# A change to a kernel

A Trainium2 kernel in Tile. Each change is traced through the code before it is run; then its result is given, and at the end why.

## The inputs

From the reference program:

~~~python
D_MODEL = 1024
BATCH = 1
SEQ = 1024
DEPTH = 2
N_MIXERS = 2
N_A_LAYERS = (DEPTH + 1) // 2
N_B_LAYERS = DEPTH // 2
CHUNK = 128
GATE_WIDTH = D_MODEL
GATE_GROUPS = 8
GATE_GROUP_DIM = GATE_WIDTH // GATE_GROUPS
WINDOW_DILATIONS = ((128, 1), (512, 4), (2048, 16))
N_DIL_GROUPS = len(WINDOW_DILATIONS)
ATT_HEADS = 8
HEAD_DIM = 64
ATT_WIDTH = ATT_HEADS * HEAD_DIM
N_BUCKETS = 32
MAX_EXACT = N_BUCKETS // 2
REL_MAX_DISTANCE = max(w for w, _ in WINDOW_DILATIONS)
D_FF = 4 * D_MODEL
EPS = 1e-6
NEG_INF = -1e30
kernel_name = "interleaved_gmlp_dilated_attention_trunk"
_drawn_inputs = setup_inputs
def setup_inputs(seed: int = 0) -> dict:
    key = jax.random.key(seed)
    ks = jax.random.split(key, 16)
    f32 = jnp.float32
    nrm = lambda k, shape, s: jax.random.normal(k, shape, f32) * s
    qkv_cols = 3 * N_DIL_GROUPS * ATT_HEADS * HEAD_DIM
    return {
        "x": jax.random.normal(ks[0], (BATCH, SEQ, D_MODEL), f32),
        "mix_norm_g": 1.0 + nrm(ks[1], (DEPTH, D_MODEL), 0.05),
        "mlp_norm_g": 1.0 + nrm(ks[2], (DEPTH, D_MODEL), 0.05),
        "final_norm_g": 1.0 + nrm(ks[3], (D_MODEL,), 0.05),
        "a_w_in": nrm(ks[4], (N_A_LAYERS, D_MODEL, 2 * GATE_WIDTH), D_MODEL ** -0.5),
        "a_ln_g": 1.0 + nrm(ks[5], (N_A_LAYERS, GATE_WIDTH), 0.05),
        "a_ln_b": nrm(ks[6], (N_A_LAYERS, GATE_WIDTH), 0.02),
        "a_w_s": nrm(ks[7], (N_A_LAYERS, GATE_GROUPS, CHUNK, CHUNK), CHUNK ** -0.5),
        "a_b_s": 1.0 + nrm(ks[8], (N_A_LAYERS, GATE_GROUPS, CHUNK), 0.1),
        "a_w_out": nrm(ks[9], (N_A_LAYERS, GATE_WIDTH, D_MODEL), GATE_WIDTH ** -0.5),
        "b_w_qkv": nrm(ks[10], (N_B_LAYERS, D_MODEL, qkv_cols), D_MODEL ** -0.5),
        "b_w_out": nrm(ks[11], (N_B_LAYERS, ATT_WIDTH, D_MODEL), ATT_WIDTH ** -0.5),
        "rel_bias": nrm(ks[12], (N_BUCKETS, N_DIL_GROUPS * ATT_HEADS), 0.5),
        "w_up": nrm(ks[13], (DEPTH, D_MODEL, D_FF), D_MODEL ** -0.5),
        "w_down": nrm(ks[14], (DEPTH, D_FF, D_MODEL), D_FF ** -0.5),
    }
def setup_inputs(seed=0):
    import zlib
    import numpy as np
    out = dict(_drawn_inputs(seed))
    spreads = {}
    factors = {'a_ln_g': 2.7, 'a_ln_b': 6.621}
    for name, (base, spread) in spreads.items():
        noise = np.random.default_rng([zlib.crc32(name.encode()), seed]).standard_normal(out[name].shape)
        drawn = base * np.exp(spread * noise) if base else spread * noise
        out[name] = __import__('jax').numpy.asarray(drawn.astype(out[name].dtype))
    for name, factor in factors.items():
        out[name] = (out[name] * factor).astype(out[name].dtype)
    return out
~~~

## The kernel

This version passes the check below. Parts that the changes do not touch are left out, as marked.

~~~python
from contextlib import ExitStack
import numpy as np
import concourse.bass as bass
import concourse.tile as tile
from concourse import mybir
from concourse._compat import with_exitstack
from concourse.masks import make_identity
F32 = mybir.dt.float32
F32R = mybir.dt.float32r
AF = mybir.ActivationFunctionType
ALU = mybir.AluOpType
PSUM = bass.MemoryType.PSUM
DRAM = bass.MemoryType.DRAM
P = 128
D = 1024
S = 1024
HALF = 512
KT = D // P
EPS = 1e-6
NEG = 1e30
BIG = 3.0e38
DIL = (1, 4, 16)
VEC = 384
def half(s):
    return slice(s * HALF, (s + 1) * HALF)
def blk(b, n=1):
    return slice(b * P, (b + n) * P)
class Event:
    def __init__(self):
        self.t = None
class Flow:
    def __init__(self):
        self.t, self.side = 0.0, []
    def add(self, gen, after=0.0):
        self.side.append([gen, (None, self.t + after)])
    def pe(self, ns):
        self.t += ns
    def ready(self, s):
        ev, at = s[1]
        if ev is None:
            return at
        return None if ev.t is None else ev.t + at
    def step(self, s):
        try:
            w = next(s[0])
            s[1] = (w[0], w[1]) if isinstance(w, tuple) else (None, self.t + w)
        except StopIteration:
            self.side.remove(s)
    def pump(self):
        while True:
            for s in self.side:
                at = self.ready(s)
                if at is not None and at <= self.t:
                    self.step(s)
                    break
            else:
                return
    def run(self, ns):
        self.t += ns
        self.pump()
    def until(self, there):
        while not there():
            at = [a for a in (self.ready(s) for s in self.side) if a is not None]
            self.t = max(self.t, min(at))
            self.pump()
    def drain(self):
        while self.side:
            at = [a for a in (self.ready(s) for s in self.side) if a is not None]
            self.t = max(self.t, min(at))
            self.pump()
ORDER = (1, 2, 0)
COL = 0.422
TRANSPOSE = 115.0
PRIO = 60
MMB = 3
NT = 11
LAT = dict(sum=2600.0, rms=2600.0, tile=1600.0, gate=8500.0, soft=4700.0, turn=4200.0, fe=1300.0, v=2000.0, qk=4000.0, merge=2600.0, out=700.0, fex=3.0, ve=1600.0)
@with_exitstack
def trunk(ctx: ExitStack, tc: tile.TileContext, xT, w_u, w_v, w_o, w_s, b_s, w_qkv, w_bo, rel,
          w_up, w_dn, w_dl, vecs, onehot, outT):
    nc = tc.nc
    flow = Flow()
    const = ctx.enter_context(tc.tile_pool(name="const", bufs=1))
    slots = ctx.enter_context(tc.tile_pool(name="slots", bufs=38))
    wpool = ctx.enter_context(tc.tile_pool(name="wpool", bufs=8))
    tpool = ctx.enter_context(tc.tile_pool(name="tpool", bufs=8))
    small = ctx.enter_context(tc.tile_pool(name="small", bufs=4))
    psm = ctx.enter_context(tc.tile_pool(name="psm", bufs=MMB, space=PSUM))
    psa = ctx.enter_context(tc.tile_pool(name="psa", bufs=8 - MMB, space=PSUM))
    dram = ctx.enter_context(tc.tile_pool(name="dram", bufs=2, space=DRAM))
    ctx.enter_context(tc.manual_schedule(engines={mybir.EngineType.PE}))
    def temp():
        return tpool.tile([P, HALF], F32, tag="t", name="t", bufs=NT)
    def spare():
        return tpool.tile([P, HALF], F32, tag="b", name="b", bufs=2)
    def rtemp():
        return tpool.tile([P, HALF], F32R, tag="t", name="tr", bufs=NT)
    def slot(shape=(P, S), dtype=F32, name="s"):
        return slots.tile(list(shape), dtype, tag="s", name=name)
    class Pair:
        def __init__(self, t):
            self.hi, self.lo = t[:, 0, :], t[:, 1, :]
        def split(self, src):
            n = src.shape[1]
            split(self.hi[:, 0:n], self.lo[:, 0:n], src)
            return self
        def both(self):
            return self.hi, self.lo
    def pair(name="y"):
        return Pair(slot((P, 2, HALF), F32R, name))
    def wpair(name="wp"):
        return Pair(wpool.tile([P, 2, HALF], F32R, tag="w", name=name))
    def raw():
        return tpool.tile([P, HALF], F32, tag="r", name="r", bufs=4)
    def load(src, t=None):
        src, n = src if isinstance(src, list) else [src], 0
        t = raw() if t is None else t
        for x in src:
            nc.sync.dma_start(t[:, n:n + x.shape[1]], x)
            n += x.shape[1]
        return t[:, 0:n]
    def mm_bank():
        return psm.tile([P, HALF], F32, tag="mm", name="mm")
    def at_bank():
        return psa.tile([P, HALF], F32, tag="at", name="at")
    def matmul(out, lhsT, rhs, passes=1, **kw):
        nc.tensor.matmul(out, lhsT, rhs, **kw)
        n = 1
        for d in rhs.shape[1:]:
            n *= d
        flow.pe(max(n, 64) * COL * passes)
    def transpose(out, src):
        nc.tensor.transpose(out, src, ident)
        flow.pe(TRANSPOSE)
    vec = const.tile([P, 7, KT], F32, name="vec")
    nc.scalar.dma_start(vec, vecs)
    ident = const.tile([P, P], F32, name="ident")
    make_identity(nc, ident)
    ones = const.tile([P, P], F32, name="ones")
    nc.vector.memset(ones, 1.0)
    scalars = small.tile([P, 2], F32, name="scalars", bufs=1)
# ... lines 142 to 144 left out
    h = [slot(name=f"h{k}") for k in range(KT)]
    def split(hi, lo, src):
        nc.scalar.activation(hi, src, AF.Copy)
        nc.vector.tensor_tensor(lo, src, hi.bitcast(F32), op=ALU.subtract)
    def weight(src, place=None):
        place = place or (lambda name: wpool.tile([P, D], F32R, tag="w", name=name))
        lo, hi = place("wlo"), place("whi")
        for i in range(2):
            split(hi[:, half(i)], lo[:, half(i)], load(src[:, half(i)]))
        return hi, lo
    def mm(bank, w, cols, x, ks=None):
        hi, lo = w
        n = len(cols)
        for k in range(n) if ks is None else ks:
            c = cols[k]
            flow.until(lambda: len(x) > k)
            matmul(bank, hi[:, c], x[k][0], start=(k == 0), stop=False)
            matmul(bank, hi[:, c], x[k][1], start=False, stop=False)
            matmul(bank, lo[:, c], x[k][0], start=False, stop=(k == n - 1))
            flow.pump()
    KCOLS = [blk(k) for k in range(KT)]
    def rsqrt(src, scale, out=None):
        n = src.shape[1]
        sd = small.tile([P, n], F32, tag="sd", name="sd")
        nc.scalar.activation(sd, src, AF.Sqrt, bias=eps, scale=scale)
        v = small.tile([P, n], F32, tag="rv", name="rv")
        nc.vector.tensor_scalar(v, src, scale, EPS, op0=ALU.mult, op1=ALU.add)
        r = small.tile([P, n], F32, tag="rr", name="rr")
        nc.vector.reciprocal(r, sd)
        a = small.tile([P, n], F32, tag="ra", name="ra")
        nc.vector.tensor_tensor(a, r, v, op=ALU.mult)
        nc.vector.scalar_tensor_tensor(a, a, -0.5, r, op0=ALU.mult, op1=ALU.mult)
        q = small.tile([P, n], F32, tag="rq", name="rq") if out is None else out
        nc.vector.scalar_tensor_tensor(q, a, 1.5, r, op0=ALU.add, op1=ALU.mult)
        return q
    class Square:
        def __init__(self, cols, two=False):
            self.cols, self.acc, self.two = cols, None, two
            self.n = cols.stop - cols.start
        def add(self, k):
            sq = temp()[:, 0:self.n]
            nc.scalar.activation(sq, h[k][:, self.cols], AF.Square)
            if k == 0:
                self.acc = sq
                self.parts = [sq]
            elif self.two and k in (1, KT - 1):
                self.parts.append(sq)
            elif self.two and k % 2:
                nc.vector.tensor_tensor(self.parts[1], self.parts[1], sq, op=ALU.add)
            elif k < KT - 1:
                nc.gpsimd.tensor_tensor(self.acc, self.acc, sq, op=ALU.add)
            elif self.n < HALF:
                self.parts.append(sq)
            else:
                nc.vector.tensor_tensor(self.acc, self.acc, sq, op=ALU.add)
        def rms(self, out=None):
            ps = at_bank()
            nb = self.n // P
            for b in range(nb):
                for i, x in enumerate(self.parts):
                    matmul(ps[:, b:b + 1], x[:, blk(b)], ones[:, 0:1], passes=2, start=(i == 0),
                           stop=(i == len(self.parts) - 1))
            with tc.high_priority(offset=PRIO):
                return rsqrt(ps[:, 0:nb], 1.0 / D, out)
    class Direct(Square):
        def __init__(self, cols):
            super().__init__(cols)
            self.parts, self.ps = [], [at_bank() for _ in range(self.n // P)]
        def add(self, k):
            sq = temp()[:, 0:self.n]
            nc.scalar.activation(sq, h[k][:, self.cols], AF.Square)
            self.parts.append(sq)
            if k > 1:
                self.sum(k - 2)
        def sum(self, k):
            for b, ps in enumerate(self.ps):
                matmul(ps[:, 0:1], self.parts[k][:, blk(b)], ones[:, 0:1], passes=2, start=k == 0, stop=k == KT - 1)
        def rms(self, out=None):
            for k in range(KT - 2, KT):
                self.sum(k)
            with tc.high_priority(offset=PRIO):
                v = temp()[:, 0:len(self.ps)]
                for b, ps in enumerate(self.ps):
                    nc.vector.tensor_copy(v[:, b:b + 1], ps[:, 0:1])
                return rsqrt(v, 1.0 / D, out)
    def spread(r):
        pb = at_bank()
        for b in range(r.shape[1]):
            transpose(pb[:, blk(b)], r[:, b:b + 1].to_broadcast([P, P]))
        return pb
    def normed(sq, gi, out):
        r = sq.rms()
        yield LAT["rms"]
        pb = spread(r)
        for k in range(KT):
            t = temp()
            nc.vector.scalar_tensor_tensor(t, h[k][:, sq.cols], vec[:, gi, k:k + 1], pb, op0=ALU.mult, op1=ALU.mult)
            hi, lo = pair().both()
            split(hi, lo, t)
            yield LAT["tile"]
            out.append((hi, lo))
    def start_norm(sq, gi):
        out = []
        flow.add(normed(sq, gi, out), LAT["sum"])
        return out
    def add_h(o, cols, ps):
        x = h[o][:, cols]
        nc.vector.tensor_tensor(x, x, ps, op=ALU.add)
    LAG = 3
    def lagged(n, load, w, cols, out, ys):
        lag = len(w)
        for s in range(2):
            b = [at_bank() if s or m >= MMB else mm_bank() for m in range(lag)]
            for k in range(len(cols)):
                for m in range(lag):
                    mm(b[m], w[m], cols, ys[s], (k,))
                    if k == len(cols) - 1:
                        out(m, s, b[m])
        for m in range(lag, n):
            both(load(m), cols, ys, lambda s, b: out(m, s, b))
    def both(w, cols, ys, out):
        for s in range(2):
            b = mm_bank()
            mm(b, w, cols, ys[s])
            out(s, b)
    SEVEN = (5, 6, 1, 7, 3, 2, 4)
    def three(bank, w, c, x, start, stop, own=slice(0, HALF), **kw):
        matmul(bank, w.hi[:, c], x.hi[:, own], start=start, stop=False, **kw)
        matmul(bank, w.hi[:, c], x.lo[:, own], start=False, stop=False, **kw)
        matmul(bank, w.lo[:, c], x.hi[:, own], start=False, stop=stop, **kw)
    def product(bank, w, xs, more=False):
        for k, x in enumerate(xs):
            three(bank, w, blk(k), x, not more and k == 0, k == len(xs) - 1, skip_group_check=True)
            flow.pump()
    def mixed():
        got = []
        def one():
            if not got:
                two = slot((P, 2, HALF), F32, "r2")
                got.extend([raw(), two[:, 1, :], raw(), two[:, 0, :]])
            return got.pop()
        return one
    class Weights:
        def __init__(self, src, own=None, place=None, late=(2, 5, 6, 7, 3)):
            self.own, self.place, self.late = own or raw, place or wpair, late
            self.w = {}
            self.r = {ij: load(src(*ij), self.own()) for ij in ((1, 0), (1, 1), (0, 0), (0, 1))}
        def __getitem__(self, p):
            return self.w[p]
        def split(self, p, src):
            self.w[p] = self.place().split(src)
        def steps(self):
            r, tt = self.r, nc.gpsimd.tensor_tensor
            self.split(4, r[1, 1])
            r3 = temp()[:, 0:r[0, 0].shape[1]]
            tt(r3, r[0, 0], r[1, 0], op=ALU.subtract)
            tt(r[1, 0], r[1, 0], r[1, 1], op=ALU.add)
            tt(r[1, 1], r[1, 0], r[0, 0], op=ALU.subtract)
            yield
            self.split(1, r[0, 0])
            tt(r[0, 0], r[0, 1], r[1, 1], op=ALU.subtract)
            yield
            src = {2: r[0, 1], 5: r[1, 0], 6: r[1, 1], 7: r3, 3: r[0, 0]}
            for p in self.late:
                self.split(p, src[p])
                yield
    FIRST = (3, 6, 2, 7, 5)
    def ahead(w):
        it = w.steps() if w else iter(())
        return lambda: next(it, None)
    def plain(src):
        w = {}
        for j in range(2):
            for i in range(2):
                w[i, j] = wpair().split(load(src(i, j)))
        return w
    def up(layer, q):
        return lambda i, j: w_up[layer, q, i, j]
    def classical(x, first, s, banks):
        for n, (j, k) in enumerate((j, k) for j in range(2) for k in range(4)):
            xs = x.blocks[j, s]
            flow.until(lambda: len(xs) > k)
            for t, b in enumerate(banks):
                three(b, first[t // 2][t % 2, j], blk(k), xs[k], n == 0, n == 7)
                flow.pump()
    class Terms:
        def __init__(self):
            self.blocks = {(j, s): [] for j in range(2) for s in range(2)}
            self.t = {1: self.blocks[0, 0], 2: self.blocks[1, 0], 3: self.blocks[1, 1], 4: [], 5: [], 6: [], 7: []}
            self.kept, self.formed = [], False
        def first(self, sq, gi):
            r = sq.rms()
            yield LAT["rms"]
            pb = spread(r)
            for k in range(KT):
                if k < 4:
                    self.kept.append(slot((P, 2, HALF), F32, "keep"))
                y = self.kept[k % 4][:, k // 4, :]
                nc.vector.scalar_tensor_tensor(y, h[k][:, sq.cols], vec[:, gi, k:k + 1], pb, op0=ALU.mult, op1=ALU.mult)
                x = pair().split(y)
                yield LAT["tile"]
                self.blocks[k // 4, 0].append(x)
                if k >= 4:
                    nc.gpsimd.tensor_tensor(y, y, self.kept[k % 4][:, 0, :], op=ALU.subtract)
        def second(self, sq, gi, then=None):
            r = sq.rms()
            yield 2 * LAT["rms"]
            pb = spread(r)
            raws = [slot((P, 2, HALF), F32, "raws") for _ in range(4)]
            for j in range(2):
                for k in range(4):
                    o, y = 4 * j + k, raws[k][:, j, :]
                    nc.vector.scalar_tensor_tensor(y, h[o][:, sq.cols], vec[:, gi, o:o + 1], pb, op0=ALU.mult, op1=ALU.mult)
                    x = pair().split(y)
                    yield LAT["tile"]
                    self.blocks[j, 1].append(x)
            if then:
                then()
            tt, sums = nc.vector.tensor_tensor, []
            for k in range(5):
                if k < 4:
                    z, y0, t1, t2 = raws[k], self.kept[k][:, 0, :], temp(), temp()
                    tt(t1, z[:, 0, :], y0, op=ALU.subtract)
                    tt(t2, z[:, 1, :], t1, op=ALU.subtract)
                    sums.append((t1, t2))
                if k:
                    for p, t in zip((5, 6), sums[k - 1]):
                        self.t[p].append(pair(f"t{p}").split(t))
                yield LAT["tile"]
            for z, y in zip(raws, self.kept):
                nc.gpsimd.tensor_tensor(y[:, 0, :], z[:, 1, :], z[:, 0, :], op=ALU.subtract)
                nc.gpsimd.tensor_tensor(y[:, 1, :], y[:, 1, :], y[:, 0, :], op=ALU.subtract)
            self.formed = True
        def rest(self):
            flow.until(lambda: self.formed)
            for k, x in enumerate(self.kept):
                t3, t4 = x[:, 0, :], x[:, 1, :]
                if k == 3:
                    t4 = temp()
                    nc.gpsimd.tensor_copy(t4, x[:, 1, :])
                self.t[7].append(pair("t3").split(t3))
                self.t[4].append(pair("t4").split(t4))
    def start_terms(sq, s, gi, terms, *then):
        flow.add((terms.second if s else terms.first)(sq, gi, *then), (1 + s) * LAT["sum"])
    vg = {}
    wsh = slot((P, 8, P), F32R, "wsh")
    wsl = slot((P, 8, P), F32R, "wsl")
    rb = slot((P, 8, P), F32, "rb")
    rsb = slot(name="rsb")
    rs = const.tile([P, 8], F32, name="rs")
    ys = [[], []]
    sq = [Square(half(0)), Square(half(1))]
    def load_x(s, k):
        nc.sync.dma_start(h[k][:, half(s)], xT[k * P:(k + 1) * P, half(s)])
    def scaled(s, k):
        x, g = h[k][:, half(s)], vec[:, 0, k:k + 1]
        hi, lo = pair().both()
        if (s, k) == (0, 0):
            nc.vector.tensor_scalar(hi, x, g, None, op0=ALU.mult)
        else:
            nc.scalar.activation(hi, x, AF.Copy, scale=g)
        nc.vector.scalar_tensor_tensor(lo, x, g, hi.bitcast(F32), op0=ALU.mult, op1=ALU.subtract)
        ys[s].append((hi, lo))
        sq[s].add(k)
    def spread_rms(s):
        pb = spread(rs[:, 4 * s:4 * s + 4])
        nc.scalar.activation(rsb[:, half(s)], pb, AF.Copy)
        yield 0
    def gate_weights():
        for i in range(2):
            wsr = temp()
            w3 = wsr.rearrange("p (g t) -> p g t", g=4)
            nc.scalar.dma_start(w3, w_s[:, 4 * i:4 * i + 4, :])
            nc.gpsimd.affine_select(w3, w3, pattern=[[0, 4], [1, P]], compare_op=ALU.is_ge, fill=0.0,
                                    base=0, channel_multiplier=-1)
            split(wsh[:, 4 * i:4 * i + 4, :], wsl[:, 4 * i:4 * i + 4, :], w3)
            bs = temp()
            nc.scalar.dma_start(bs, b_s[:, i * HALF:(i + 1) * HALF].partition_broadcast(P))
            yield 6000
            ps = at_bank()
            matmul(ps, ones, wsr, passes=4, start=True, stop=True)
            for g in range(4):
                m = 4 * i + g
                nc.vector.scalar_tensor_tensor(rb[:, m, :], ps[:, blk(g)], vec[:, 6, m:m + 1],
                                               bs[:, blk(g)], op0=ALU.mult, op1=ALU.add)
    v_done = [Event() for _ in range(8)]
    gated = [Event() for _ in range(8)]
    def spatial():
        for n in range(8):
            yield v_done[n], 600
            v = vg[n]
            st = small.tile([P, 2, 6], F32, tag="bn", name="bn")
            for i in range(2):
                nc.vector.bn_stats(st[:, i, :], v[:, i * HALF:(i + 1) * HALF])
            mv = small.tile([P, 2], F32, tag="mv", name="mv")
            nc.vector.bn_aggr(mv, st.rearrange("p a b -> p (a b)"))
            r = rsqrt(mv[:, 1:2], 1.0)
            parts = []
            for i in range(2):
                t, hi, lo = temp(), rtemp(), rtemp()
                c = slice(i * HALF, (i + 1) * HALF)
                nc.vector.tensor_scalar(t, v[:, c], mv[:, 0:1], r, op0=ALU.subtract, op1=ALU.mult)
                split(hi, lo, t)
                parts.append((hi, lo))
            yield LAT["gate"]
            for i in range(2):
                hi, lo = parts[i]
                ps = at_bank()
                for g in range(4):
                    o, m = ps[:, blk(g)], 4 * i + g
                    matmul(o, hi[:, blk(g)], wsh[:, m, :], start=True, stop=False)
                    matmul(o, hi[:, blk(g)], wsl[:, m, :], start=False, stop=False)
                    matmul(o, lo[:, blk(g)], wsh[:, m, :], start=False, stop=True)
                for g in range(4):
                    m = 4 * i + g
                    nc.vector.scalar_tensor_tensor(v[:, blk(m)], ps[:, blk(g)], vec[:, 5, m:m + 1], rb[:, m, :],
                                                   op0=ALU.mult, op1=ALU.add)
                yield 500
            gated[n].t = flow.t
    def v_out(banks, chunks):
        for n in chunks:
            for f in range(2):
                if (n, f) in banks:
                    if n not in vg:
                        vg[n] = slot(name="vg")
                    nc.scalar.activation(vg[n][:, half(f)], banks.pop((n, f)), AF.Gelu, scale=rs[:, n:n + 1])
            v_done[n].t = v_done[n].t or flow.t
    for gi, chunks in enumerate(((0, 1, 2), (3, 4, 5), (6, 7))):
        banks = {}
        for k in range(KT):
            if gi == 0:
                load_x(0, k)
            if gi == 0:
                scaled(0, k)
            w = weight(w_v[k])
            if gi == 0 and k > 5:
                load_x(1, k - 6)
            if gi == 0 and k == 7:
                flow.add(gate_weights())
            if gi == 1:
                if k < 6:
                    load_x(1, k + 2)
                if k == 0:
                    flow.add(spatial())
                    scaled(1, 0)
                if k < 7:
                    scaled(1, k + 1)
            if k == 0:
                for i, n in enumerate(chunks):
                    for f in range(2):
                        banks[n, f] = mm_bank() if 2 * i + f >= 6 - MMB else at_bank()
            order = [(e, i, n, f) for i, n in enumerate(chunks) for f in range(2) for e in range(3)]
            if gi == 0 and k == 0:
                order.sort(key=lambda t: (t[0], t[3]))
            for e, i, n, f in order:
                x, c = ys[n // 4][k], blk(n % 4)
                matmul(banks[n, f], x[e == 1][:, c], w[e == 2][:, half(f)], start=(k == 0 and e == 0),
                       stop=(k == 7 and e == 2))
                if e == 2:
                    flow.pump()
                if k == 7 and e == 2 and f == 1:
                    if i == 0 and gi < 2:
                        sq[gi].rms(rs[:, 4 * gi:4 * gi + 4])
                        flow.add(spread_rms(gi), 4000)
                    else:
                        v_out(banks, chunks[:i + 1])
    def u_out(m, s, ps):
        t = temp()
        nc.vector.tensor_tensor(t, ps, rsb[:, half(s)], op=ALU.mult)
        nc.scalar.activation(t, t, AF.Gelu)
        for b in range(4):
            x = vg[4 * s + b][:, blk(m)]
            nc.vector.tensor_tensor(x, x, t[:, blk(b)], op=ALU.mult)
    def u_split(s):
        out = []
        for m in range(8):
            hi, lo = pair().both()
            for b in range(4):
                split(hi[:, blk(b)], lo[:, blk(b)], vg[4 * s + b][:, blk(m)])
            out.append((hi, lo))
        return out
    us = []
    for tiles in ((0, 1, 2), (3,), (4,), (5, 6, 7)):
        w = [weight(w_u[m]) for m in tiles]
        for s in range(2):
            for i, m in enumerate(tiles):
                b = mm_bank()
                mm(b, w[i], KCOLS, ys[s])
                flow.until(lambda: gated[4 * s + 3].t is not None)
                u_out(m, s, b)
            if tiles[-1] == 7:
                us.append(u_split(s))
    sq = [Square(half(0)), Square(half(1))]
    terms = Terms()
    for tiles in ((0, 1), (2,), (3,), (4, 5, 6, 7)):
        w = [weight(w_o[m]) for m in tiles]
        for s in range(2):
            for i, m in enumerate(tiles):
                b = mm_bank()
                mm(b, w[i], KCOLS, us[s])
                add_h(m, half(s), b)
                sq[s].add(m)
            if tiles[-1] == 7:
                start_terms(sq[s], s, 1, terms)
                if s == 0:
                    first = [plain(up(0, q)) for q in range(2)]
    hidden = {}
    def hidden_tile(k, what):
        if (k, what) not in hidden:
            hidden[k, what] = dram.tile([P, HALF], F32, tag=f"hid{k}_{what}", name=f"hid{k}_{what}", bufs=1)
        return hidden[k, what]
    def kept(k, terms):
        for what, t in terms.items():
            nc.sync.dma_start(hidden_tile(k, what), t)
    def squared(t, src=None):
        nc.scalar.activation(t, t if src is None else src, AF.Relu)
        nc.scalar.activation(t, t, AF.Square)
    def hidden_terms(q, c11, c21, c12, c22, t2, store=True):
        t3 = spare()
        nc.vector.tensor_tensor(t3, c22, c12, op=ALU.subtract)
        nc.vector.tensor_tensor(c12, c12, c11, op=ALU.subtract)
        if store:
            kept(q, {1: c11, 3: c22, 7: t3, 5: c12})
        nc.vector.tensor_tensor(t2, c22, c12, op=ALU.subtract)
        t4 = spare()
        nc.vector.tensor_tensor(t4, c21, t2, op=ALU.subtract)
        if store:
            kept(q, {2: c21, 6: t2, 4: t4})
        return {1: c11, 3: c22, 7: t3, 5: c12, 2: c21, 6: t2, 4: t4}
    def classical_terms(q):
        c11, c12, c22, c21 = (load(hidden_tile(q, what), temp()) for what in (1, (0, 1), 3, 2))
        t3, t4 = spare(), spare()
        tt = nc.vector.tensor_tensor
        tt(t3, c22, c12, op=ALU.subtract)
        tt(c12, c12, c11, op=ALU.subtract)
        tt(c11, c22, c12, op=ALU.subtract)
        tt(t4, c21, c11, op=ALU.subtract)
        kept(q, {7: t3, 5: c12, 6: c11, 4: t4})
    def mlp(layer, x, first, last):
        def up_weights(q):
            return Weights(up(layer, q), own=mixed() if q > 3 else None, **(dict(late=FIRST) if q == 2 else {}))
        tiles = [(q, i) for q in range(2) for i in range(2)]
        c = {}
        for s in range(2):
            banks = [at_bank() if (n < 2) == (s == 1) else mm_bank() for n in range(4)]
            if s == 0:
                banks = [mm_bank() if n < 3 else at_bank() for n in range(4)]
            classical(x, first, s, banks)
            for b, (q, i) in zip(banks, tiles):
                c[q, i, s] = temp()
                with tc.high_priority(offset=PRIO):
                    squared(c[q, i, s], b)
                what = {(0, 0): 1, (1, 0): 2, (0, 1): (0, 1), (1, 1): 3}[i, s]
                kept(q, {what: c[q, i, s]})
            if s == 0:
                w = up_weights(2)
                for _ in w.steps():
                    pass
        x.rest()
        for q in range(2, 16):
            down = Down(layer) if q == 15 else None
            wn = down.weights(0) if down else up_weights(q + 1)
            more = ahead(wn)
            more()
            def first_sum(src):
                t = temp()
                with tc.high_priority(offset=PRIO):
                    nc.scalar.activation(t, src, AF.Copy)
                return t
            def plus(x, y, out=None):
                out = temp() if out is None else out
                with tc.high_priority(offset=PRIO):
                    nc.vector.tensor_tensor(out, x, y, op=ALU.add)
                return out
            if q == 2:
                a = mm_bank()
                product(a, w[1], x.t[1])
                more()
                u = first_sum(a)
                d = at_bank()
                product(d, w[3], x.t[3])
                more()
                b = at_bank()
                product(b, w[6], x.t[6])
                more()
                plus(u, b, u)
                product(a, w[2], x.t[2], True)
                more()
                c11 = temp()
                squared(c11, a)
                e = at_bank()
                product(e, w[7], x.t[7])
                more()
                c22 = plus(u, e)
                f = at_bank()
                product(f, w[5], x.t[5])
                more()
                plus(c22, f, c22)
                c12 = plus(u, f)
                plus(c12, d, c12)
                squared(c12)
                squared(c22)
            else:
                b = at_bank()
                product(b, w[6], x.t[6])
                more()
                u = first_sum(b)
                if down:
                    down.take(14, held, SEVEN[:4])
                a = mm_bank()
                product(a, w[1], x.t[1])
                more()
                plus(u, a, u)
                if down:
                    down.take(14, held, SEVEN[4:])
                d = at_bank()
                product(d, w[5], x.t[5])
                more()
                c22 = plus(u, d)
                if down:
                    down.early(SEVEN[:4])
                e = at_bank()
                product(e, w[7], x.t[7])
                more()
                plus(c22, e, c22)
                squared(c22)
                if down:
                    down.early(SEVEN[4:])
                product(a, w[2], x.t[2], True)
                more()
                c11 = temp()
                squared(c11, a)
                product(d, w[3], x.t[3], True)
                more()
                c12 = plus(u, d)
                squared(c12)
            product(e, w[4], x.t[4], True)
            more()
            c21 = plus(u, e)
            squared(c21)
            if q in (5, 8):
                classical_terms((q - 5) // 3)
            if q < 14:
                hidden_terms(q, c11, c21, c12, c22, u)
            elif q == 14:
# ... lines 690 to 695 left out
    class Down:
        def __init__(self, layer):
            self.layer = layer
            self.order = [14, *range(14)]
            self.x = {k: {} for k in self.order}
            self.u = {}
            self.todo = [(t % 4, range(max(0, t - 3), min(t, 14) + 1)) for t in range(18)]
        def weights(self, t, **kw):
            a, ks = self.todo[t]
            runs = []
            for k in (self.order[i] for i in ks):
                if runs and k == runs[-1][1]:
                    runs[-1][1] += 1
                else:
                    runs.append([k, k + 1])
            return Weights(lambda i, j: [w_dn[self.layer, a, i, j][:, lo * P:hi * P] for lo, hi in runs], **kw)
        def take(self, k, src, which):
            for p in which:
                self.x[k][p] = pair("hx").split(src[p])
        def early(self, which):
            src = {}
            for n, p in enumerate(which):
                if n % 2 == 0:
                    two = slot((P, 2, HALF), F32, "hr")
                src[p] = load(hidden_tile(0, p), two[:, n % 2, :])
            self.take(0, src, which)
        def inputs(self, t, which):
            k = self.order[t] if t < 15 else 0
            if k:
                self.take(k, {p: load(hidden_tile(k, p), temp()) for p in which}, which)
        def run(self, w):
            for t, (a, ks) in enumerate(self.todo):
                hs = {(i, s): h[a + 4 * i][:, half(s)] for i in range(2) for s in range(2)}
                wn = None
# ... lines 730 to 733 left out
                def xs(p):
                    return [self.x[self.order[k]][p] for k in ks]
                def add(i, s, src, engine=nc.vector):
                    with tc.high_priority(offset=PRIO if engine is nc.vector else 0):
                        engine.tensor_tensor(hs[i, s], hs[i, s], src, op=ALU.add)
# ... lines 739 to 789 left out
        def ends(self, s):
            if s == 0:
                self.xe = {}
                self.we = [pair("we").split(load(w_dl[self.layer, a], temp())) for a in range(4)]
            for j in range(2):
                self.xe[j, s] = pair("xe").split(load(hidden_tile(15, (j, s)), temp()))
        def close(self, last):
            for cols, after in last:
                s, n = cols.start // HALF, cols.stop - cols.start
                own = slice(cols.start - s * HALF, cols.stop - s * HALF)
                sq = (Direct if n < HALF and cols.stop == S else Square)(cols)
                for o in range(8):
                    b = mm_bank()
# ... lines 803 to 809 left out
    tab = small.tile([33, 24], F32, name="tab", bufs=1)
    nc.vector.memset(tab[32:33, :], NEG)
    nc.scalar.dma_start(tab[0:32, :], rel)
    bvec = dram.tile([8, 3, VEC], F32, name="bvec", bufs=1)
    def bias_rows():
        for g in range(3):
            oh = temp()
            nc.scalar.dma_start(oh[0:33, 0:VEC], onehot[:, g, :])
            yield 12000
            ps = at_bank()
            matmul(ps[0:8, 0:VEC], tab[:, 8 * g:8 * g + 8], oh[0:33, 0:VEC], passes=4, start=True, stop=True)
            bv = temp()
            nc.vector.tensor_copy(bv[0:8, 0:VEC], ps[0:8, 0:VEC])
            nc.sync.dma_start(bvec[:, g, :], bv[0:8, 0:VEC])
    flow.add(bias_rows())
    units = [(hp, g) for hp in range(4) for g in ORDER]
    NU = len(units)
    def qkv(*tiles):
        at = [3 * (units[i][0] * 3 + units[i][1]) + m for i, m in tiles]
        return lambda i, j: w_qkv[at[i]][:, half(j)]
    xa = Terms()
    firsts = []
    hd = [dram.tile([P, S], F32, tag=f"hd{k}", name=f"hd{k}", bufs=1) for k in range(KT)]
    def spill():
        for k in range(KT):
            nc.sync.dma_start(hd[k], h[k])
    def begin_attention(sq):
        if not firsts:
            firsts.extend(plain(qkv(*t)) for t in (((0, 0), (0, 1)), ((0, 2), (1, 0))))
            start_terms(sq, 0, 2, xa)
        else:
            start_terms(sq, 1, 2, xa, spill)
# ... lines 842 to 860 left out
    def permuted(t, s, g):
        d = DIL[g]
        if g == 0:
            return t[:, half(s)]
        n = HALF // d
        return t.rearrange("p (r q) -> p q r", r=d)[:, s * n:(s + 1) * n, :]
    def own(t, g):
        return t if g == 0 else t.rearrange("p (q r) -> p q r", r=DIL[g])
    class Unit:
        pass
    U = []
    for hp, g in units:
        u = Unit()
        u.hp, u.g = hp, g
        u.qk, u.scored, u.v, u.pv = Event(), Event(), Event(), Event()
        u.V, u.left, u.vt, u.tiles, u.out = None, 2, {}, {}, 0
        U.append(u)
    merged = {(hp, i): Event() for hp in range(4) for i in range(2)}
    valued = {(hp, i): Event() for hp in range(4) for i in range(2)}
    def place(g, kb):
        return (kb % 2, kb // 2) if g == 1 else (kb // 4, kb % 4)
# ... lines 882 to 899 left out
    def put(dst, a, b):
        if b is None:
            nc.scalar.activation(dst, a, AF.Copy)
        else:
            nc.vector.tensor_tensor(dst, a, b, op=ALU.add)
    def out_v(i, s, a, b):
        u = U[i]
        ready = []
        with tc.high_priority(offset=PRIO):
            if u.g < 2:
                t = temp()
                put(t if u.g == 0 else t.rearrange("p (r q) -> p q r", r=4), own(a, u.g),
                    None if b is None else own(b, u.g))
                ready.append((s, t))
            else:
                for e in range(2):
# ... lines 916 to 945 left out
    def out(tile, s, a, b=None, over=False):
        i, m = tile
        if m == 2:
            out_v(i, s, a, b)
        else:
            out_qk(i, m, s, a, b, over)
    def seven(w, x, more, put_out, begun=None, first=False):
        def one(p, bank=None):
            new = bank is None
            bank = mm_bank() if new else bank
            product(bank, w[p], x.t[p], p in (2, 3, 4) and not (first and p == 3))
            more()
            return bank
        def copied(src):
            t = temp()
            with tc.high_priority(offset=PRIO):
                nc.scalar.activation(t, src, AF.Copy)
            return t
        def plus(x, y, out=None):
            out = temp() if out is None else out
            with tc.high_priority(offset=PRIO):
                nc.vector.tensor_tensor(out, x, y, op=ALU.add)
            return out
# ... lines 969 to 997 left out
    def geometry(g, j):
        if g == 2:
            keys = [(2 * j, 1), (2 * j + 1, 1)]
        elif g == 1:
            keys = [(2 * j, 1), (2 * j, 2)]
        else:
            keys = [(2 * j - 1, 2) if j else (0, 1), (2 * j, 2)]
        at = [0, keys[0][1] * P]
        return keys, at, at[1] + keys[1][1] * P
    def scores(u, j):
# ... lines 1008 to 1018 left out
        for hd in range(2):
            p = temp()
            for i in range(2):
# ... lines 1022 to 1027 left out
                nc.scalar.activation(p[:, c], p[:, c], AF.Exp, bias=m, scale=-1.0, accum_out=dn)
            ps.append(p)
        return ps
    def turned(u, j, ps, last=False):
        _, _, width = geometry(u.g, j)
        out = []
        for p in ps:
            pt = at_bank()
            for b in range(width // P):
                transpose(pt[:, blk(b)], p[:, blk(b)])
            ph, pl = pair("p").both() if last else (rtemp(), rtemp())
            with tc.high_priority(offset=PRIO):
                split(ph[:, :width], pl[:, :width], pt[:, :width])
            out.append((ph, pl))
        return out
    def values(u, j, pts):
        keys, at, _ = geometry(u.g, j)
        parts = {}
        for i in range(2):
            for x in range(keys[i][1]):
                parts.setdefault(keys[i][0] + x, []).append((at[i] + x * P, i * P))
        pv = at_bank()
        for hd in range(2):
            lst = list(parts.items())
            for n, (kb, cs) in enumerate(lst):
                pc, oc, w = cs[0][0], hd * 2 * P + cs[0][1], len(cs) * P
                tv, at_ = place(u.g, kb)
# ... lines 1055 to 1058 left out
        for hd in range(2):
# ... lines 1060 to 1062 left out
            nc.vector.tensor_tensor(o, o, pv[r, c], op=ALU.add)
    half_done = Event()
    def attention():
        seq = [(i, j) for i in range(NU) for j in range(4)]
        done = {}
        def begin(n):
            i, j = seq[n]
            u = U[i]
            if j == 0:
                u.st = small.tile([P, 8, 2, 2], F32, tag=f"st{u.g}", name=f"st{u.g}", bufs=2)
# ... lines 1073 to 1081 left out
        ts = begin(0)
        for n, (i, j) in enumerate(seq[:-4]):
            u = U[i]
            yield max(0.0, ts + LAT["soft"] - flow.t)
# ... lines 1086 to 1106 left out
        def pair(x):
            yield u.v, 0
            if x == 0:
                u.N = slot(name="N")
            for j in (2 * x, 2 * x + 1):
                values(u, j, pts[j])
            valued[u.hp, x].t = flow.t
# ... lines 1114 to 1124 left out
    def exchange(u):
        g = u.g
        sc = dram.tile([S, 4], F32, tag=f"sc{g}", name=f"sc{g}")
# ... lines 1128 to 1134 left out
        e = small.tile([P, 8, 2, 2], F32, tag=f"ex{g}", name=f"ex{g}", bufs=1)
# ... lines 1136 to 1138 left out
    def merge(hp, i):
# ... lines 1140 to 1144 left out
        mn = small.tile([P, 4, 2], F32, tag="mn", name="mn", bufs=2)
        nc.vector.tensor_tensor(mn, e[0][:, :, :, 0], e[1][:, :, :, 0], op=ALU.min)
        nc.vector.tensor_tensor(mn, mn, e[2][:, :, :, 0], op=ALU.min)
        f = small.tile([P, 3, 4, 2], F32, tag="f", name="f", bufs=2)
# ... lines 1149 to 1151 left out
        dn = small.tile([P, 4, 2], F32, tag="dn", name="dn", bufs=2)
        d2 = small.tile([P, 4, 2], F32, tag="d2", name="d2", bufs=2)
# ... lines 1154 to 1162 left out
        def factors(g):
            fe = temp()
            with tc.high_priority(offset=PRIO):
                nc.scalar.activation(fe.rearrange("p (b a c) -> p b a c", b=4, a=2),
                                     f[:, g, :, :, None].to_broadcast([P, 4, 2, 64]), AF.Copy)
            return fe
        def spread_factors(fe):
            pb = at_bank()
            for b in range(4):
                transpose(pb[:, blk(b)], fe[:, blk(b)])
            return pb
# ... lines 1174 to 1188 left out
        N = us_[0].N[:, half(i)]
# ... lines 1190 to 1194 left out
        if hp < 3:
            if i == 0:
                kept_N[hp] = dram.tile([P, S], F32, tag=f"N{hp}", name=f"N{hp}", bufs=1)
# ... lines 1198 to 1203 left out
    def split_N(hp, i, N):
        hi, lo = pair("o").both()
        split(hi, lo, N)
        outs[hp, i] = (hi, lo)
    wbo = {}
    def proj_load(hp):
        if hp not in wbo:
            wbo[hp] = weight(w_bo[hp], lambda name: slot(dtype=F32R, name=name))
    def proj_mm(hp, i, m, b, start, stop):
        proj_load(hp)
        w, x = wbo[hp], outs[hp, i]
        matmul(b, w[0][:, blk(m)], x[0], start=start, stop=False)
        matmul(b, w[0][:, blk(m)], x[1], start=False, stop=False)
        matmul(b, w[1][:, blk(m)], x[0], start=False, stop=stop)
    def project_three(i, m):
        b = mm_bank()
        for hp in range(3):
            proj_mm(hp, i, m, b, hp == 0, hp == 2)
        with tc.high_priority(offset=PRIO):
            add_h(m, half(i), b)
        flow.pump()
    def project_last(i, rest):
        for m in range(8):
            b = mm_bank()
            for hp in range(3) if m in rest else ():
                proj_mm(hp, i, m, b, hp == 0, False)
            proj_mm(3, i, m, b, m not in rest, True)
            add_h(m, half(i), b)
            sq[i].add(m)
            flow.pump()
    def ahead_of_last():
        N = [slot(name="N") for _ in range(3)]
# ... lines 1236 to 1266 left out
    xa.rest()
    for n, two in enumerate(quads):
        wn = Weights(qkv(*quads[n + 1])) if n + 1 < len(quads) else None
        more = ahead(wn)
# ... lines 1271 to 1285 left out
    for i in range(2):
        flow.until(lambda: (3, i) in outs)
        project_last(i, rest if i else ())
        start_terms(sq[i], i, 3, terms)
    first.append(plain(up(1, 1)))
    quarter = lambda i: slice(i * 256, (i + 1) * 256)
    def final(sq):
        n, far = HALF // sq.n, {}
        for k in {0: (1, 3, 5), 512: (0, 4), 768: (0,)}[sq.cols.start]:
            far[k] = temp().rearrange("p (k t) -> p k t", k=n)
# ... lines 1296 to 1314 left out
    def finish(sq):
        flow.add(final(sq), LAT["sum"])
    mlp(1, terms, first, [(half(0), finish), (quarter(2), finish), (quarter(3), finish)])
    flow.drain()
def _bucket(d):
    n_buckets, exact, far = 32, 16, 2048
    nf = np.maximum(d, 1).astype(np.float32)
    large = exact + (np.log(nf / np.float32(exact)) / np.float32(np.log(far / exact))
                     * np.float32(n_buckets - exact)).astype(np.int32)
    return np.where(d < exact, d, np.minimum(large, n_buckets - 1))
def _onehot():
    e = np.zeros((33, 3, VEC), np.float32)
    rel = np.arange(VEC) - (P - 1)
    for g, d in enumerate(DIL):
        ok = (rel >= 0) & (rel <= P)
        row = np.where(ok, _bucket(np.clip(rel, 0, P) * d), 32)
        e[row, g, np.arange(VEC)] = np.where(ok, -1.0, 1.0)
    return e
def _stationary(w):
    k, m = w.shape
    return np.ascontiguousarray(w.reshape(k // P, P, m // P, P).transpose(2, 1, 0, 3).reshape(m // P, P, k))
def kernel(**inputs):
# ... lines 1337 to 1341 left out
    qkv = a["b_w_qkv"][0].reshape(D, 3, 3, 4, P).transpose(0, 3, 2, 1, 4).reshape(D, 36 * P)
    up = a["w_up"].reshape(2, 2, 4, P, 2, 16, P).transpose(0, 5, 4, 1, 3, 2, 6).reshape(2, 16, 2, 2, P, HALF)
    dn = a["w_down"].reshape(2, 2, 16, P, 2, 4, P).transpose(0, 5, 4, 1, 3, 2, 6)
    arrays = {
# ... lines 1346 to 1349 left out
        "w_s": a["a_w_s"][0].transpose(2, 0, 1),
        "b_s": a["a_b_s"][0].reshape(1, D),
        "w_qkv": _stationary(qkv),
        "w_bo": a["b_w_out"][0].reshape(4, P, D),
        "rel": a["rel_bias"],
        "w_up": up,
        "w_dn": dn[..., 0:15, :].reshape(2, 4, 2, 2, P, 15 * P),
        "w_dl": dn[..., 15, :].transpose(0, 1, 4, 2, 3, 5).reshape(2, 4, P, HALF),
        "vecs": np.stack([col(a["mix_norm_g"][0]), col(a["mlp_norm_g"][0]), col(a["mix_norm_g"][1]),
                          col(a["mlp_norm_g"][1]), col(a["final_norm_g"]), col(a["a_ln_g"][0]),
# ... lines 1360 to 1364 left out
    for name, v in arrays.items():
        v = np.ascontiguousarray(v)
        maps[f"in_{name}"] = v
        args.append(nc.dram_tensor(f"in_{name}", v.shape, mybir.dt.from_np(v.dtype), kind="ExternalInput").ap())
    args.append(nc.dram_tensor("outT", (D, S), F32, kind="ExternalOutput").ap())
# ... lines 1370 to 1374 left out
~~~

## The check

Each version is built for the chip and then run in the instruction-level simulator with its race detector on. The run must end, and the outputs must be finite and agree with the reference within bounds. A version can fail by a data race, a semaphore race, a deadlock, NaN or inf, wrong values, a read of memory that it has not written, or a refusal by the build. The simulator fills memory that was never written with NaN and refuses most reads of bytes that still belong to an earlier tile. Tile gives a tile its slot at its first write; tiles of one tag take their slots in the order in which the code first writes them, while other ready work may be reordered; a deadlock over slots is found when the kernel is built.

## Change 1, to the kernel above

~~~diff
--- before.py
+++ after.py
@@ -411,22 +411,27 @@
         nc.scalar.activation(rsb[:, half(s)], pb, AF.Copy)
         yield 0
     def gate_weights():
+        parts = []
         for i in range(2):
             wsr = temp()
             w3 = wsr.rearrange("p (g t) -> p g t", g=4)
             nc.scalar.dma_start(w3, w_s[:, 4 * i:4 * i + 4, :])
+            bs = temp()
+            nc.scalar.dma_start(bs, b_s[:, i * HALF:(i + 1) * HALF].partition_broadcast(P))
             nc.gpsimd.affine_select(w3, w3, pattern=[[0, 4], [1, P]], compare_op=ALU.is_ge, fill=0.0,
                                     base=0, channel_multiplier=-1)
-            split(wsh[:, 4 * i:4 * i + 4, :], wsl[:, 4 * i:4 * i + 4, :], w3)
-            bs = temp()
-            nc.scalar.dma_start(bs, b_s[:, i * HALF:(i + 1) * HALF].partition_broadcast(P))
-            yield 6000
+            parts.append((wsr, bs))
+        yield 5000
+        for i, (wsr, bs) in enumerate(parts):
+            split(wsh[:, 4 * i:4 * i + 4, :], wsl[:, 4 * i:4 * i + 4, :], wsr.rearrange("p (g t) -> p g t", g=4))
             ps = at_bank()
             matmul(ps, ones, wsr, passes=4, start=True, stop=True)
             for g in range(4):
                 m = 4 * i + g
                 nc.vector.scalar_tensor_tensor(rb[:, m, :], ps[:, blk(g)], vec[:, 6, m:m + 1],
                                                bs[:, blk(g)], op0=ALU.mult, op1=ALU.add)
+        rb_done.t = flow.t
+    rb_done = Event()
     v_done = [Event() for _ in range(8)]
     gated = [Event() for _ in range(8)]
     def spatial():
@@ -447,6 +452,7 @@
                 split(hi, lo, t)
                 parts.append((hi, lo))
             yield LAT["gate"]
+            yield rb_done, 0
             for i in range(2):
                 hi, lo = parts[i]
                 ps = at_bank()
@@ -480,13 +486,13 @@
             if gi == 0 and k > 5:
                 load_x(1, k - 6)
             if gi == 0 and k == 7:
+                scaled(1, 0)
                 flow.add(gate_weights())
             if gi == 1:
                 if k < 6:
                     load_x(1, k + 2)
                 if k == 0:
                     flow.add(spatial())
-                    scaled(1, 0)
                 if k < 7:
                     scaled(1, k + 1)
             if k == 0:
~~~

### Trace

1. Hunks in order.
 - `gate_weights`: a list `parts` now holds two `(wsr, bs)` pairs. Four tag-"t" tiles are live at once. The DMA loads and `affine_select` for both halves come first, then one `yield 5000`. After it come both `split` calls into `wsh`/`wsl`, two `at_bank()` tiles, eight writes of `rb`, and `rb_done.t = flow.t`.
 - `rb_done = Event()` is created after the function.
 - `spatial`: `yield rb_done, 0` follows the gate yield.
 - V loop: `scaled(1, 0)` moves from gi=1, k=0 to gi=0, k=7, before `flow.add(gate_weights())`.

2. Moved reads. `scaled(1, 0)` reads `h[0][:, half(1)]`. At gi=0, `if gi == 0 and k > 5: load_x(1, k - 6)` issues `load_x(1, 0)` at k=6 and `load_x(1, 1)` at k=7, both traced before the call. Tile therefore has the write to order. `ys[1]` receives index 0 there, then `scaled(1, k + 1)` appends 1 to 7 over gi=1, k=0..6. Each list index is present when `ys[n // 4][k]` uses it. `sq[1].add(0)` still runs first and sets `acc`.

3. Names. Is `rb_done` bound when used? The generators first run inside `pump`, long after the assignment, and only an attribute is set. In `spatial` the local `parts` is a different variable. `yield rb_done, 0` is a tuple, so `step` stores `(event, 0)` and `ready` returns None until `t` is set.

4. Could flow stall in `until` with an empty `at`? While `rb_done.t` is None, `gate_weights` is itself in `side` with a numeric time, so `min(at)` has an entry. The generator ends by setting the event. Later chunks find it set and continue at once.

5. Order of `wsh`, `wsl`, `rb` against readers. Their writes all come after `yield 5000` now, so could `spatial` read first? A chunk's matmuls come after `yield rb_done, 0`, and the event is set after the last `rb` write of i=1. All eight groups of all three tensors precede every reader in the trace, so Tile sees read-after-write dependencies.

6. Tag "t", 11 slots. At the end of gi=0 the live tiles are `sq[0].acc`, its last square, `sq[1].acc`, and two `wsr` plus two `bs`: 7. The first two go with the `rms` matmul, leaving 5. `spatial` chunk 0 adds t, hi, lo twice: 6 more, making 11. `scaled(1, 1)` asks for a twelfth. Is this a cycle?

7. The two `t` tiles of chunk 0 die in their `split`, so what is held for PE is 5 + 4 = 9, and two slots circulate. A `sq[1]` square dies in the GpSimd add. Nothing that frees these needs a "t" tile beyond chunk 0's six: `split` first writes its own hi/lo, which come next in order and for which slots remain, and the add writes `acc`.

8. Does PE reach the work that frees the four gate tiles? A k-step of gi=0 is 18 matmuls at 512 × 0.422 = 216 ns, about 3.9 µs. The gate step starts at about 0.65 µs into k=7 and resumes 5 µs later, inside gi=1. Chunk 0 of `spatial` starts only after gi=0's V output, +600, and waits 8500 more before its matmuls. On PE's fixed order the gate matmuls therefore come before those of chunk 0. They need `ones` and `wsr`, whose slots come earlier in the tag order. The intervening V matmuls need `ys` pairs and weights, which use tags "s", "w" and "r", not "t". No cycle.

9. PSUM. In gi=1 three of six banks are `at_bank()`, so 2 of psa's 5 remain. The spread tile and both gate tiles use them in turn. Spread is freed by the ScalarE copy to `rsb`; the first gate tile by four VectorE reads of `ps` needing `bs` and `vec`. None depends on a later PE instruction. The `rms` bank is freed through `rsqrt`, whose printed lines need only small tiles.

10. Tag "s": h 8, ys pairs 16, `wsh`, `wsl`, `rb`, `rsb` 4, vg 8: 36 of 38. No release is needed in this phase, so the new first-write order cannot block.

11. Operands. `wsr.rearrange("p (g t) -> p g t", g=4)` is the shape `w3` had; `affine_select` stays on SBUF, and the moved instructions keep engines and dtypes. `split` reads `wsr` after `affine_select`, and the fp32 matmul reads the same masked bytes. GpSimd touches no PSUM, which the Trainium skill's PSUM page forbids.

12. Left-out lines (such as 142–144) do not touch these tiles as far as printed names show. Riskiest is the four held "t" tiles beside chunk 0's six; PE meeting the gate matmuls before chunk 0's closes it. Late gate data would only stall PE. A pass is expected.

Verdict before the run: it passes the check (chance of passing: 88 in 100).

### Result

The version passed the check.

## Why change 1 passed

A near version read memory that it had not written, or went out of bounds:

~~~text
RuntimeError: Attempt to read data for sbuf tensor rb_102 (id: 20) accessed memory that's uninitialized
~~~

From that version to this one:

~~~diff
--- before.py
+++ after.py
@@ -412,14 +412,17 @@
         yield 0
     def gate_weights():
+        parts = []
         for i in range(2):
             wsr = temp()
             w3 = wsr.rearrange("p (g t) -> p g t", g=4)
             nc.scalar.dma_start(w3, w_s[:, 4 * i:4 * i + 4, :])
+            bs = temp()
+            nc.scalar.dma_start(bs, b_s[:, i * HALF:(i + 1) * HALF].partition_broadcast(P))
             nc.gpsimd.affine_select(w3, w3, pattern=[[0, 4], [1, P]], compare_op=ALU.is_ge, fill=0.0,
                                     base=0, channel_multiplier=-1)
-            split(wsh[:, 4 * i:4 * i + 4, :], wsl[:, 4 * i:4 * i + 4, :], w3)
-            bs = temp()
-            nc.scalar.dma_start(bs, b_s[:, i * HALF:(i + 1) * HALF].partition_broadcast(P))
-            yield 8000
+            parts.append((wsr, bs))
+        yield 5000
+        for i, (wsr, bs) in enumerate(parts):
+            split(wsh[:, 4 * i:4 * i + 4, :], wsl[:, 4 * i:4 * i + 4, :], wsr.rearrange("p (g t) -> p g t", g=4))
             ps = at_bank()
             matmul(ps, ones, wsr, passes=4, start=True, stop=True)
@@ -428,4 +431,6 @@
                 nc.vector.scalar_tensor_tensor(rb[:, m, :], ps[:, blk(g)], vec[:, 6, m:m + 1],
                                                bs[:, blk(g)], op0=ALU.mult, op1=ALU.add)
+        rb_done.t = flow.t
+    rb_done = Event()
     v_done = [Event() for _ in range(8)]
     gated = [Event() for _ in range(8)]
@@ -448,4 +453,5 @@
                 parts.append((hi, lo))
             yield LAT["gate"]
+            yield rb_done, 0
             for i in range(2):
                 hi, lo = parts[i]
~~~

The place most easily broken is the read of `rb[:, m, :]` in `spatial` against the `rb` writes in `gate_weights`. Both are generators placed by modelled time. Tile orders a read only after writes the code has already issued; one issued later gives it nothing to wait for. Here `rb_done.t = flow.t` follows the last `rb` write, and `yield rb_done, 0` holds chunk 0 until then, so all eight groups are always issued first.

The near version lacks both lines and has `yield 8000` inside its loop. Measured from the start of gi=0, k=7, the gate work begins near 0.65 µs, so the first half of `rb` is due at 8.65 µs and issued near 9.1 µs; the second yield counts from after that half's matmul, so the second half comes near 18 µs. `v_done[0]` is set near 2.8 µs, but `spatial` is added only at gi=1, k=0 and first pumped near 4.75 µs, when the 600 has passed; `LAT["gate"]` of 8500 puts the first half's reads near 14 µs and, after its matmuls and 500 more, the read of groups 4 to 7 past 15 µs, ahead of their write. The message names `rb_102`; that these groups are the bytes is likely. `wsh` and `wsl` were safe there, since the second `split` stood before the second yield. In the kernel before the change `yield 6000` put the second half near 14.5 µs, against a read of those groups near 15.4 µs: only a small timing margin protected it.

The deciding rule comes from the code's order of issue and the check's unwritten-memory test.

On a chip. No chip run of this version is shown, and a pass in the simulator leaves that open.

The trace in hindsight. The forecast was right. Step 5 decided it: the event is set "after the last `rb` write of i=1", and readers follow the wait. Step 6 is false in "its last square": `Square(half(0))` has n equal to HALF, so at k=7 the square is added into `acc` on VectorE and freed there, not held for the `rms` matmul. The live tiles are therefore 6, not "7". The later "leaving 5" and "5 + 4 = 9" stand. Step 6 is also false in "`scaled(1, 1)` asks for a twelfth": that call stands before the first pump of gi=1, k=0, which starts `spatial`, so its square comes before chunk 0's six tiles and `scaled(1, 2)` is the next to ask; step 7's argument covers that too. The result settles the doubts over "t" slots, PSUM banks and the empty `min(at)`: the build and simulator run ended. No step rested on left-out lines.

To carry over. When generators paced by modelled time write and read one constant tensor, check that an event, not a delay, makes every write be issued before the first read, counting each yield inside the writer's loop.
